# A change to a kernel

A Trainium2 kernel in Tile for eight cores. Each change is traced through the code before it is run; then its result is given, and at the end why.

## The inputs

From the reference program:

~~~python
D_MODEL = 1024
BATCH = 1
SEQ = 256
DEPTH = 1
HEAD_DIM = 64
FOX_HEADS = 6
DIL_CONFIGS = ((128, 1), (512, 4), (2048, 16))
DIL_HEADS_PER_GROUP = 2
DIL_GROUPS = len(DIL_CONFIGS)
DIL_HEADS = DIL_HEADS_PER_GROUP * DIL_GROUPS
MEM_HEADS = 4
MEM_LEN = 256
FOX_W = FOX_HEADS * HEAD_DIM
DIL_W = DIL_HEADS * HEAD_DIM
MEM_W = MEM_HEADS * HEAD_DIM
N_BRANCHES = 3
QBLK = 128
DBLK = 128
T5_BUCKETS = 32
T5_MAX_EXACT = T5_BUCKETS // 2
T5_MAX_DISTANCE = 2048
N_EXPERTS = 32
TOP_K = 4
D_FF_EXPERT = D_MODEL
SWIGLU_LIMIT = 7.0
SWIGLU_ALPHA = 1.702
EBLK = 128
LN_EPS = 1e-5
DEEPNORM_ALPHA = (2 * DEPTH) ** 0.25
DEEPNORM_BETA = (8 * DEPTH) ** -0.25
OFF_FOX_QKV = 0
OFF_FOX_F = OFF_FOX_QKV + 3 * FOX_W
OFF_DIL_QKV = OFF_FOX_F + FOX_HEADS
OFF_MEM_Q = OFF_DIL_QKV + 3 * DIL_W
OFF_GATES = OFF_MEM_Q + MEM_W
D_IN = OFF_GATES + N_BRANCHES * D_MODEL
kernel_name = 'hybrid_fox_dilated_mem_moe_block'
~~~

The reference program's inputs, by name, type and shape, before any split over the cores:

~~~text
x: bfloat16 [1, 256, 1024]
mem: bfloat16 [1, 256, 1024]
w_in: bfloat16 [1, 1024, 5638]
b_fgate: bfloat16 [1, 6]
t5_bias: bfloat16 [32, 6]
w_mem_kv: bfloat16 [1, 1024, 512]
w_br_fox: bfloat16 [1, 384, 1024]
w_br_dil: bfloat16 [1, 384, 1024]
w_br_mem: bfloat16 [1, 256, 1024]
w_out: bfloat16 [1, 1024, 1024]
ln1_g: bfloat16 [1, 1024]
ln1_b: bfloat16 [1, 1024]
w_router: bfloat16 [1, 1024, 32]
b_router: bfloat16 [1, 32]
w_exp_in: bfloat16 [1, 32, 1024, 2048]
b_exp_in: bfloat16 [1, 32, 2048]
w_exp_out: bfloat16 [1, 32, 1024, 1024]
b_exp_out: bfloat16 [1, 32, 1024]
ln2_g: bfloat16 [1, 1024]
ln2_b: bfloat16 [1, 1024]
~~~

## The kernel

This version passes the check below. Lines that stand in the diff are not repeated here, as marked.

~~~python
import math
import numpy as np
import ml_dtypes
from concourse import bass, mybir
BF = mybir.dt.bfloat16
F32 = mybir.dt.float32
ALU = mybir.AluOpType
ACT = mybir.ActivationFunctionType
AX = mybir.AxisListType
GROUPS = [list(range(8))]
NEG = -1.0e30
ALPHA = 2.0 ** 0.25
C = 64
AXES = ("core_a", "core_b", "hbm")
def input_shard_spec():
    return {
        "w_br_fox": (None, None, AXES),
        "w_br_dil": (None, None, AXES),
        "w_br_mem": (None, None, AXES),
        "w_out": (None, AXES, None),
        "w_exp_in": (None, AXES, None, None),
        "b_exp_in": (None, AXES, None),
        "w_exp_out": (None, AXES, None, None),
        "b_exp_out": (None, AXES, None),
    }
def _bucket(dist):
    d = np.asarray(dist, dtype=np.int32)
    nf = np.maximum(d, 16).astype(np.float32)
    large = 16 + (np.log(nf / np.float32(16)) / np.float32(math.log(2048 / 16)) * np.float32(16)).astype(np.int32)
    large = np.minimum(large, 31)
    return np.where(d < 16, d, large)
def _bias_tables():
    t = np.zeros((8, 33, 512), np.float32)
    i = np.arange(512)
    d = 255 - i
    for c in range(8):
        if c < 3:
            ok = d >= 0
        elif c < 6:
            dil = (1, 4, 16)[c - 3]
            ok = (d >= 0) & (d % dil == 0) & (d // dil <= 128)
            b = _bucket(np.clip(d, 0, None))
            for k in range(512):
                if ok[k]:
                    t[c, b[k], k] = 1.0
        else:
            ok = np.ones(512, bool)
        t[c, 32] = np.where(ok, 0.0, NEG)
    return t.astype(ml_dtypes.bfloat16)
def _consts():
    p = np.arange(128)
    ident = np.eye(128, dtype=np.float32)
    cols = [ident]
    cols.append(-(p[:, None] <= p[None, :]).astype(np.float32))
    cols.append((p[:, None] < p[None, :]).astype(np.float32))
    cols.append(ident[::-1])
    selz = np.zeros((128, 240), np.float32)
    selz[p, 112 + p % 16] = 1.0
    cols.append(selz)
    ct = (p // 64) * 16 + p % 16
    cols.append((ct[:, None] == ct[None, :]).astype(np.float32) / 1024.0)
    qs = np.zeros((128, 128), np.float32)
    for q in range(4):
        qs[q] = ((p // 16) % 4 == q)
    cols.append(qs)
    cols.append(np.tile(np.arange(1, C + 1, dtype=np.float32)[None], (128, 1)))
    return np.concatenate(cols, axis=1).astype(ml_dtypes.bfloat16)
def _percore():
    f = np.zeros((8, 128, 256), np.float32)
    for c in range(8):
        for t in range(16):
            f[c, 16 * c + t, 112 + t] = 1.0
        f[c, :, 240] = 1.0 if c < 3 else 0.0
        f[c, :, 241] = 1.0 if 3 <= c < 6 else 0.0
    return f.astype(ml_dtypes.bfloat16)
def kernel(tc, ins, outs):
    nc = tc.nc
    ET = mybir.EngineType
    with tc.manual_schedule(engines={ET.SP, ET.PE}):
        _body(tc, ins, outs)
def _body(tc, ins, outs):
    nc = tc.nc
    v, s, g, pe, sp = nc.vector, nc.scalar, nc.gpsimd, nc.tensor, nc.sync
    out = outs[0]
    x = ins["x"][0]
    mem = ins["mem"][0]
    w_in = ins["w_in"][0]
    w_mem = ins["w_mem_kv"][0]
    cst_d = nc.inline_tensor(_consts(), name="cst_tab")
    pc_d = nc.inline_tensor(_percore(), name="pc_tab")
    oht_d = nc.inline_tensor(_bias_tables(), name="oht_tab")
    NCST = cst_d.shape[1]
    per = tc.alloc_tile_pool(name="per", bufs=1)
    ex0 = tc.alloc_tile_pool(name="ex0", bufs=1)
# ... lines 95 to 102 stand in the diff
            tc.add_manual_dep(i.ins, big[-depth].ins.name,
                              mybir.DependencyInfo(mybir.DependencyClass.Sync, mybir.DependencyReason.DATA),
                              reason="bound the DMA backlog")
        big.append(i)
    def W(val, lo, hi):
        return nc.s_assert_within(val, lo, hi, skip_runtime_bounds_check_because="bounded by core index")
    x_sb = att.tile([128, 2, 1024], BF, name="x_sb")
    srct = att.tile([128, 2, 1024], BF, name="srct")
    cst = per.tile([128, NCST], BF, name="cst")
    xr = x.rearrange("(c p) d -> p c d", p=128)
    mr = mem.rearrange("(c p) d -> p c d", p=128)
    s.dma_start(out=cst[:], in_=cst_d[:, :])
    bound(sp.dma_start(out=x_sb[:], in_=xr), 5)
    ident = cst[:, 0:128]
    ntri = cst[:, 128:256]
    ustr = cst[:, 256:384]
    flip = cst[:, 384:512]
    selz = cst[:, 512:752]
    Lb = cst[:, 752:880]
    qsel = cst[0:4, 880:1008]
    iota1 = cst[:, 1008:1008 + C]
    pid = sp.partition_id()
    is3 = (pid >= 3)
    is6 = (pid >= 6)
    oht = att.tile([33, 512], BF, name="oht")
    tab = att.tile([33, 2], BF, name="tab")
    pc = att.tile([128, 256], BF, name="pc")
    wf = att.tile([128, 8, 2], BF, name="wf")
    bfg = att.tile([1, 2], BF, name="bfg")
    wq = att.tile([128, 8, 128], BF, name="wq")
    wk = att.tile([128, 8, 128], BF, name="wk")
    wv = att.tile([128, 8, 128], BF, name="wv")
# ... lines 135 to 141 stand in the diff
    lt6 = sp.snap(1 - is6)
    ge6 = sp.snap(is6 * 1)
    toff = W(sp.snap((pid - 3) * 2 * is3 * (1 - is6)), 0, 4)
    foff = W(sp.snap(1152 + pid * 2 * (1 - is3)), 1152, 1156)
# ... lines 146 to 179 stand in the diff
    w1v = ins["w_exp_in"][0]
    w2v = ins["w_exp_out"][0]
    def load_expert(pool, e):
        w1 = pool.tile([128, 8, 2048], BF, name=f"w1_{e}", tag=f"w1_{e % 3}")
        w2 = pool.tile([128, 8, 1024], BF, name=f"w2_{e}", tag=f"w2_{e % 3}")
        kk = 4 if e == 3 else 2
        dep = 3 if e == 3 else 4
        for nn in (0, 2, 1, 3):
            for k0 in range(0, 8, kk):
# ... lines 189 to 197 stand in the diff
    Wt[1] = load_expert(ex0, 1)
    LG = att.tile([128, 8, 8], F32, name="LG")
    OTA = att.tile([128, 8, 256], BF, name="OTA")
# ... lines 201 to 207 stand in the diff
        return cc.remote_dma_broadcast_einops(dst, srct_, remote_sem=S[i], **kw)
# ... lines 209 to 240 stand in the diff
        s.mul(hi[:], p_[:], scale)
        v.scalar_tensor_tensor(lo[:], in0=p_[:], scalar=scale, in1=hi[:], op0=ALU.mult, op1=ALU.subtract)
        return hi, lo
    p_ = ps([128, 256])
# ... lines 245 to 277 stand in the diff
                p_ = psc[h * 2 + hf]
# ... lines 279 to 294 stand in the diff
    for h in range(2):
        for hf in range(2):
            pe.matmul(psc[h * 2 + hf][:], lhsT=flip, rhs=B[:, h, 128 - 128 * hf:384 - 128 * hf], start=False, stop=False, skip_group_check=True)
    for hf in range(2):
        qs = slice(hf * 128, (hf + 1) * 128)
        for j, (qq, kk) in enumerate(((ql, kh_), (qh, kl), (qh, kh_))):
# ... lines 301 to 310 stand in the diff
    for i in range(4):
        if i % 2 == 0:
            v.tensor_scalar(Pb[:, i, :], P32[:, i, :], rden[:, i:i + 1], None, op0=ALU.mult)
        else:
            s.mul(Pb[:, i, :], P32[:, i, :], rden[:, i:i + 1])
    PT = att.tile([128, 2, 2, 256], BF, name="PT")
    oT = att.tile([128, 256], BF, name="oT")
    po = ps([128, 256])
    for h in range(2):
        p_ = ps([128, 2, 256], BF)
        for kc in range(2):
            for hf in range(2):
                pe.transpose(p_[:, kc, hf * 128:(hf + 1) * 128], Pb[:, h * 2 + hf, kc * 128:(kc + 1) * 128], ident)
        if h == 0:
            v.tensor_copy(PT[:, h], p_[:])
        else:
            s.copy(PT[:, h], p_[:])
    for h in range(2):
        for kc in range(2):
            pe.matmul(po[h * 64:(h + 1) * 64, :], lhsT=vv[:, kc, h * 64:(h + 1) * 64], rhs=PT[:, h, kc, :], start=kc == 0, stop=kc == 1)
    v.tensor_copy(oT[:], po[:])
    inc1 = send(1, OTA[:], oT[:], repeat="R p f -> S p R f")
    cc.wait_inc(S[0], inc0, acquire=[LG[:]])
    cc.wait_inc(S[1], inc1, acquire=[OTA[:]])
    gt = att.tile([128, 3, 256], F32, name="gt")
    for b in range(3):
        p_ = ps([128, 256])
# ... lines 338 to 361 stand in the diff
    v.tensor_tensor(M[:], in0=M[:], in1=LGv[:, 5, :, 0], op=ALU.min)
    dd = att.tile([128, 3, 4], F32, name="dd")
    v.tensor_sub(dd[:], M[:].unsqueeze(1).to_broadcast([128, 3, 4]), LGv[:, 3:6, :, 0])
    s.activation(dd[:], dd[:], ACT.Exp)
    v.tensor_mul(dd[:], dd[:], LGv[:, 3:6, :, 1])
    v.tensor_add(M[:], dd[:, 0, :], dd[:, 1, :])
    v.tensor_add(M[:], M[:], dd[:, 2, :])
    v.reciprocal(M[:], M[:])
    v.tensor_mul(dd[:], dd[:], M[:].unsqueeze(1).to_broadcast([128, 3, 4]))
    wb = att.tile([128, 3, 2, 2, 64], BF, name="wb")
    ddv = dd[:].rearrange("p g (h c) -> p g c h", h=2)
    for hf in range(2):
        v.tensor_copy(wb[:, :, hf], ddv[:, :, hf, :].unsqueeze(3).to_broadcast([128, 3, 2, 64]))
    WB = [ps([128, 2, 256], tag="c") for _ in range(2)]
    for gi in range(3):
        for hf in range(2):
            pe.matmul(WB[gi // 2][:, gi % 2, hf * 128:(hf + 1) * 128], lhsT=wb[:, gi, hf].rearrange("p h f -> p (h f)"), rhs=ident,
                      start=True, stop=True)
    OTs = att.tile([128, 3, 256], BF, name="OTs")
    for gi in range(3):
        v.tensor_tensor(OTs[:, gi, :], in0=OTA[:, 3 + gi, :], in1=WB[gi // 2][:, gi % 2, :], op=ALU.mult)
    tb = att.tile([128, 3, 256], F32, name="tb")
    for b, (r0, r1) in ((0, (0, 3)), (2, (6, 8)), (1, (3, 6))):
        p_ = ps([128, 256])
        for r_ in range(r0, r1):
            pe.matmul(p_[:], lhsT=wbr[:, r_, :], rhs=OTs[:, r_ - 3, :] if b == 1 else OTA[:, r_, :], start=r_ == r0, stop=r_ == r1 - 1)
        v.scalar_tensor_tensor(tb[:, b, :], in0=gt[:, b, :], scalar=1.0, in1=p_[:], op0=ALU.add, op1=ALU.mult)
    mg = att.tile([128, 256], BF, name="mg")
    v.tensor_add(tb[:, 0, :], tb[:, 0, :], tb[:, 2, :])
    v.tensor_add(mg[:], tb[:, 0, :], tb[:, 1, :])
    yp = att.tile([128, 2, 1024], BF, name="yp", tag="P32")
    for ch in range(2):
        for n in range(2):
            p_ = ps([128, 512])
            pe.matmul(p_[:], lhsT=mg[:, ch * 128:(ch + 1) * 128], rhs=wo[:, n * 512:(n + 1) * 512], start=True, stop=True)
            if n == 0:
                v.tensor_scalar(yp[:, ch, n * 512:(n + 1) * 512], p_[:], 0.5 / ALPHA, None, op0=ALU.mult)
# ... lines 399 to 464 stand in the diff
    v.scalar_tensor_tensor(gx[:, 32:64], in0=ee[:], scalar=sm[:], in1=gx[:, 0:32], op0=ALU.mult, op1=ALU.subtract)
    cc.wait_inc(S[3], inc, acquire=[H[:]])
    xchg(4, GA[:], gx[:], repeat="R (c t) f -> S (R t) c f", sizes={"c": 2})
    att.release()
    ex2 = tc.alloc_tile_pool(name="ex2", bufs=1, reuse_waits="tile")
    mo = tc.alloc_tile_pool(name="mo", bufs=1, reuse_waits="tile")
    Wt[2] = load_expert(ex2, 2)
    pid_v = v.partition_id()
    onesb = mo.tile([128, 128], BF, name="onesb")
    v.memset(onesb[:], 1.0)
    G4 = mo.tile([128, 2, 4], F32, name="G4")
    v.tensor_tensor(G4[:], in0=GA[:, :, bass.ds(pid_v * 4, 4)], in1=GA[:, :, bass.ds(pid_v * 4 + 32, 4)], op=ALU.add)
    mk = mo.tile([128, 2, 4], BF, name="mk")
    v.tensor_scalar(mk[:], G4[:], 0.0, None, op0=ALU.is_gt)
    pp = ps([128, 2, 4])
    pe.matmul(pp[:, 0, :], lhsT=ustr, rhs=mk[:, 0, :], start=True, stop=True)
    pe.matmul(pp[:, 1, :], lhsT=onesb[:], rhs=mk[:, 0, :], start=True, stop=False)
    pe.matmul(pp[:, 1, :], lhsT=ustr, rhs=mk[:, 1, :], start=False, stop=True)
    pm = mo.tile([128, 2, 4], F32, name="pm")
    v.scalar_tensor_tensor(pm[:], in0=pp[:], scalar=1.0, in1=mk[:], op0=ALU.add, op1=ALU.mult)
    D = mo.tile([128, 2, 4, C], BF, name="D")
    GD = mo.tile([128, 2, 4, 2, C], BF, name="GD")
    for ch in range(2):
        v.tensor_tensor(D[:, ch], in0=iota1.unsqueeze(1).to_broadcast([128, 4, C]),
                        in1=pm[:, ch, :].unsqueeze(2).to_broadcast([128, 4, C]), op=ALU.is_equal)
    xg = mo.tile([128, 4, 8, C], BF, name="xg")
    for ch in range(2):
        for dup in range(2):
            g.tensor_tensor(GD[:, ch, :, dup, :], in0=D[:, ch], in1=G4[:, ch, :].unsqueeze(2).to_broadcast([128, 4, C]), op=ALU.mult)
    g4b = mo.tile([128, 2, 4], BF, name="g4b")
    v.tensor_copy(g4b[:], G4[:])
    actb = mo.tile([128, 4, 8, C], BF, name="actb")
    Y = mo.tile([128, 4, 1024], BF, name="Y")
    GT = mo.tile([128, 4, 256], BF, name="GT")
    G4T = mo.tile([128, 256], BF, name="G4T")
    v.memset(G4T[:], 0.0)
    acc = [[None, None], [None, None]]
    yp2 = mo.tile([128, 2, 1024], BF, name="yp2")
    def combine(n, e):
        for ch in range(2):
            pe.matmul(acc[n][ch][:], lhsT=GT[:, e, ch * 128:(ch + 1) * 128], rhs=Y[:, e, n * 512:(n + 1) * 512],
                      start=False, stop=e == 3, skip_group_check=True)
    for e in range(4):
        if e == 3:
            Wt[3] = load_expert(ex0, 3)
        w1, w2 = Wt[e]
        for kq in range(2):
            p_ = ps([128, 4, C])
            for k4 in range(4):
                k = kq * 4 + k4
                for ch in range(2):
                    pe.matmul(p_[:, k4, :], lhsT=H[:, ch, k * 128:(k + 1) * 128], rhs=D[:, ch, e, :], start=ch == 0, stop=ch == 1)
            if kq == 0:
                v.tensor_copy(xg[:, e, 0:4, :], p_[:])
            else:
                s.copy(xg[:, e, 4:8, :], p_[:])
        for half in range(2):
            pg = ps([128, 4, C])
            pl_ = ps([128, 4, C])
            for dst, m0 in ((pg, half * 4), (pl_, half * 4 + 8)):
                for mi in range(4):
                    mm = m0 + mi
                    pe.matmul(dst[:, mi, :], lhsT=b1[:, mm * 128:(mm + 1) * 128], rhs=ident[:, e:e + 1].to_broadcast([128, C]),
                              start=True, stop=False)
                    for k in range(8):
                        pe.matmul(dst[:, mi, :], lhsT=w1[:, k, mm * 128:(mm + 1) * 128], rhs=xg[:, e, k, :],
                                  start=False, stop=k == 7)
            gg = mo.tile([128, 4 * C], F32, name="gg", tag="gg", bufs=2)
            ll = mo.tile([128, 4 * C], F32, name="ll", tag="ll", bufs=2)
            th = mo.tile([128, 4 * C], F32, name="th", tag="th", bufs=2)
            v.tensor_scalar(gg[:], pg[:].rearrange("p a c -> p (a c)"), 7.0, 0.5, op0=ALU.min, op1=ALU.mult)
            s.activation(th[:], gg[:], ACT.Tanh, scale=1.702)
            v.tensor_scalar(ll[:], pl_[:].rearrange("p a c -> p (a c)"), 7.0, -7.0, op0=ALU.min, op1=ALU.max)
            v.scalar_tensor_tensor(th[:], in0=th[:], scalar=1.0, in1=gg[:], op0=ALU.add, op1=ALU.mult)
            v.scalar_tensor_tensor(actb[:, e, half * 4:half * 4 + 4, :].rearrange("p a c -> p (a c)"), in0=ll[:], scalar=1.0, in1=th[:],
                                   op0=ALU.add, op1=ALU.mult)
        if e == 0:
            p_ = ps([128, 4, 256], BF)
            for e_ in range(4):
                for ch in range(2):
                    pe.transpose(p_[:, e_, ch * 128:(ch + 1) * 128], GD[:, ch, e_].rearrange("p d c -> p (d c)"), ident)
            v.tensor_copy(GT[:, 0:2], p_[:, 0:2])
            s.copy(GT[:, 2:4], p_[:, 2:4])
            p_ = ps([4, 256], BF)
            for ch in range(2):
                pe.transpose(p_[:, ch * 128:(ch + 1) * 128], g4b[:, ch, :], ident)
            v.tensor_copy(G4T[0:4, :], p_[:])
        if e == 0:
            for n in range(2):
                for ch in range(2):
                    acc[n][ch] = ps([128, 512], tag="c")
# ... lines 556 to 569 stand in the diff
                s.copy(Y[:, e, n * 512:(n + 1) * 512], py[:])
            if e == 3:
                combine(n, e)
                v.tensor_scalar(yp2[:, 0, n * 512:(n + 1) * 512], acc[n][0][:], 1.0 / ALPHA, None, op0=ALU.mult)
                s.mul(yp2[:, 1, n * 512:(n + 1) * 512], acc[n][1][:], 1.0 / ALPHA)
                xchg(5 + n, YR[:, :, n * 512:(n + 1) * 512], yp2[:, :, n * 512:(n + 1) * 512],
                     rearrange="R (S t) c f -> S (R t) c f", sizes={"t": 16})
# ... lines 577 to 599 stand in the diff
    psA.release()
    ex0.release()
    per.release()
~~~

## The check

Each version is built for the chip and then run in the instruction-level simulator with its race detector on. The run must end, and the outputs must be finite and agree with the reference within bounds. A version can fail by a data race, a semaphore race, a deadlock, NaN or inf, wrong values, a read of memory that it has not written, or a refusal by the build. The simulator fills memory that was never written with NaN and refuses most reads of bytes that still belong to an earlier tile. Tile gives a tile its slot at its first write; tiles of one tag take their slots in the order in which the code first writes them, while other ready work may be reordered; a deadlock over slots is found when the kernel is built. The race detector takes semaphore waits and drains, with what follows from them, as order. Queue order serves between TensorE's matmuls and transposes, except in the row-tile case below; on another engine it does not order a compute instruction's write after an earlier compute instruction's read, whatever the distance. It also counts as data races, when nothing orders them, two engines on one PSUM bank and 32-partition quadrant, reads included; two matmuls from different row tiles of one tiling mode into one bank and quadrant; and two Pool instructions in which different Q7 cores both read or both write the same 16 partitions, the cores being counted from each operand's start partition. A wait on an engine's compute instruction covers its earlier compute instructions. Most reads of SBUF or PSUM bytes last written under another tensor's name are refused, padding included.

## Change 1, to the kernel above

~~~diff
--- before.py
+++ after.py
@@ -95,8 +95,8 @@
     att = tc.alloc_tile_pool(name="att", bufs=1)
     psA = tc.alloc_tile_pool(name="psA", bufs=1, space=bass.MemoryType.PSUM)
     drm = tc.alloc_tile_pool(name="drm", bufs=1, space=bass.MemoryType.DRAM)
-    def ps(shape, dt=F32, tag="b"):
-        return psA.tile(shape, dt, tag=tag, bufs=4, name=tag)
+    def ps(shape, dt=F32, tag="b", bufs=None):
+        return psA.tile(shape, dt, tag=tag, bufs={"b": 3, "c": 4, "w": 1}[tag], name=tag)
     big = []
     def bound(i, depth):
         if len(big) >= depth:
@@ -135,7 +135,24 @@
     wg = att.tile([128, 8, 3, 128], BF, name="wg")
     wbr = att.tile([128, 8, 128], BF, name="wbr")
     wo = att.tile([128, 1024], BF, name="wo")
+    B = att.tile([128, 2, 384], BF, name="B")
+    vec = att.tile([2, 512], BF, name="vec")
+    vd = drm.tile([2, 512], BF, name="vd")
+    vdap = vd[:]
+    br = per.tile([128, 32], BF, name="br")
+    b1 = per.tile([128, 2048], BF, name="b1")
+    b2 = per.tile([128, 1024], BF, name="b2")
     v.memset(tab[:], 1.0)
+    v.memset(oht[:], 0.0)
+    v.memset(wf[:], 0.0)
+    g.memset(srct[:], 0.0)
+    g.memset(B[:], 0.0)
+    v.memset(br[:], 0.0)
+    v.memset(b1[:], 0.0)
+    v.memset(b2[:], 0.0)
+    ldum = per.tile([128, 1], F32, name="ldum")
+    v.memset(ldum[:], 1.0)
+    s.activation(ldum[:], ldum[:], ACT.Ln)
     qoff = W(sp.snap(pid * 128 + is3 * (1158 - 384) + is6 * (2310 - 1158 - 384)), 0, 2438)
     koff = W(sp.snap(qoff * (1 - is6)), 0, 1414)
     moff = W(sp.snap((pid - 6) * is6 * 128), 0, 128)
@@ -146,34 +163,63 @@
     boff = W(sp.snap(pid * 2 * (1 - is3)), 0, 4)
     def kp(ap):
         return ap.rearrange("(k p) n -> p k n", p=128)
-    sp.dma_start(out=oht[:], in_=oht_d[bass.ds(pid, 1), :, :].rearrange("o p n -> (o p) n"))
+    def on6(dst, sr):
+        return sp.dma_start(out=dst, in_=sr, cond=(ge6 != 0))
+    def on0(dst, sr, a_):
+        b_ = sp.dma_start(out=dst, in_=sr, cond=(lt6 != 0))
+        tc.declare_no_dep(b_.ins, a_.ins, reason="one of the two runs")
+        bound(b_, 4)
+    sp.dma_start(out=oht[:], in_=oht_d[bass.ds(pid, 1), :, :].rearrange("o p n -> (o p) n"), cond=(lt6 != 0))
     sp.dma_start(out=tab[0:32, :], in_=ins["t5_bias"][:, bass.ds(toff, 2)])
-    bound(sp.dma_start(out=wq[:], in_=kp(w_in[:, bass.ds(qoff, 128)])), 5)
-    sp.dma_start(out=wf[:], in_=kp(w_in[:, bass.ds(foff, 2)]))
+    bound(sp.dma_start(out=wq[:], in_=kp(w_in[:, bass.ds(qoff, 128)])), 4)
+    sp.dma_start(out=wf[:], in_=kp(w_in[:, bass.ds(foff, 2)]), cond=(lt6 != 0))
     sp.dma_start(out=bfg[:], in_=ins["b_fgate"][:, bass.ds(boff, 2)])
+    bound(sp.dma_start(out=srct[:], in_=mr, cond=(ge6 != 0)), 4)
+    wka = on6(wk[:], kp(w_mem[:, bass.ds(moff, 128)]))
+    wva = on6(wv[:], kp(w_mem[:, bass.ds(moff + 256, 128)]))
+    on0(wk[:], kp(w_in[:, bass.ds(koff + 384, 128)]), wka)
+    XS = att.tile([128, 2, 8, 256], BF, name="XS")
+    xT = XS[:, 0]
+    selp = pe.snap(pe.partition_id() >= 6)
+    selp = W(selp, 0, 1)
+    sTk = [XS[:, bass.ds(selp, 1), k, :].rearrange("p o n -> p (o n)") for k in range(8)]
+    def transp(dst, sr):
+        for q in range(2):
+            p_ = ps([128, 4, 256], BF)
+            for kk in range(4):
+                for ch in range(2):
+                    pe.transpose(p_[:, kk, ch * 128:(ch + 1) * 128], sr[:, ch, (q * 4 + kk) * 128:(q * 4 + kk + 1) * 128], ident)
+            if q == 0:
+                v.tensor_copy(dst[:, q * 4:q * 4 + 4, :], p_[:])
+            else:
+                s.copy(dst[:, q * 4:q * 4 + 4, :], p_[:])
+    ones = att.tile([128, 128], BF, name="ones")
+    v.memset(ones[:], 1.0)
+    nones = att.tile([128, 128], BF, name="nones")
+    v.memset(nones[:], -1.0)
+    def warm(n):
+        for _ in range(n):
+            pw = ps([128, 256], tag="w", bufs=1)
+            pe.matmul(pw[:], lhsT=ident, rhs=cst[:, 0:256], start=True, stop=True)
+    transp(XS[:, 0], x_sb)
+    pt = ps([2, 512], tag="c")
+    pe.matmul(pt[:], lhsT=tab[:], rhs=oht[:], start=True, stop=True)
+    v.tensor_copy(vec[:], pt[:])
+    sp.dma_start(out=vd[:], in_=vec[:])
+    on0(wv[:], kp(w_in[:, bass.ds(koff + 768, 128)]), wva)
     sp.dma_start(out=pc[:], in_=pc_d[bass.ds(pid, 1), :, :].rearrange("o p n -> (o p) n"))
-    sp.dma_start(out=srct[:], in_=mr, cond=(ge6 != 0))
-    bound(sp.dma_start(out=srct[:], in_=xr, cond=(lt6 != 0)), 5)
-    sp.dma_start(out=wk[:], in_=kp(w_mem[:, bass.ds(moff, 128)]), cond=(ge6 != 0))
-    bound(sp.dma_start(out=wk[:], in_=kp(w_in[:, bass.ds(koff + 384, 128)]), cond=(lt6 != 0)), 5)
-    sp.dma_start(out=wv[:], in_=kp(w_mem[:, bass.ds(moff + 256, 128)]), cond=(ge6 != 0))
-    bound(sp.dma_start(out=wv[:], in_=kp(w_in[:, bass.ds(koff + 768, 128)]), cond=(lt6 != 0)), 5)
     for b in range(3):
-        bound(sp.dma_start(out=wg[:, :, b, :], in_=kp(w_in[:, bass.ds(pid * 128 + 2566 + b * 1024, 128)])), 5)
+        bound(sp.dma_start(out=wg[:, :, b, :], in_=kp(w_in[:, bass.ds(pid * 128 + 2566 + b * 1024, 128)])), 4)
+        if b == 0:
+            sp.dma_start(out=B[:], in_=bass.AP(vdap.tensor, vdap.offset, [[1, 128], [512, 2], [1, 384]]), cond=(lt6 != 0))
     for nm_, h0, nh in (("w_br_fox", 0, 3), ("w_br_dil", 3, 3), ("w_br_mem", 6, 2)):
         bound(sp.dma_start(out=wbr[:, h0:h0 + nh, :], in_=ins[nm_][0].rearrange("(h p) n -> p h n", p=128)), 5)
     bound(sp.dma_start(out=wo[:], in_=ins["w_out"][0]), 5)
     lnq = per.tile([4, 4, 256], BF, name="lnq")
     for i, nm_ in enumerate(("ln1_g", "ln1_b", "ln2_g", "ln2_b")):
         g.dma_start(out=lnq[:, i, :], in_=ins[nm_][0].rearrange("(q f) -> q f", q=4))
-    wr = per.tile([128, 8, 32], BF, name="wr")
-    g.dma_start(out=wr[:], in_=kp(ins["w_router"][0]))
-    br = per.tile([128, 32], BF, name="br")
-    b1 = per.tile([128, 2048], BF, name="b1")
-    b2 = per.tile([128, 1024], BF, name="b2")
-    g.memset(br[:], 0.0)
-    g.memset(b1[:], 0.0)
-    g.memset(b2[:], 0.0)
+    wr = per.tile([128, 4, 64], BF, name="wr")
+    g.dma_start(out=wr[:], in_=ins["w_router"][0].rearrange("(q p j) n -> p q (j n)", q=4, j=2))
     g.dma_start(out=br[0:1, :], in_=ins["b_router"][:, :])
     g.dma_start(out=b1[0:4, :], in_=ins["b_exp_in"][0])
     g.dma_start(out=b2[0:4, :], in_=ins["b_exp_out"][0])
@@ -189,9 +235,11 @@
                 bound(sp.dma_start(out=w1[:, k0:k0 + kk, nn * 512:(nn + 1) * 512],
                                    in_=kp(w1v[e, k0 * 128:(k0 + kk) * 128, nn * 512:(nn + 1) * 512])), dep)
         for n in range(2):
-            for k0 in range(0, 8, kk):
+            k0 = 0
+            for kk in ((4, 2, 1, 1) if e == 3 and n == 1 else (4, 4) if e == 3 else (2, 2, 2, 2)):
                 bound(sp.dma_start(out=w2[:, k0:k0 + kk, n * 512:(n + 1) * 512],
                                    in_=kp(w2v[e, k0 * 128:(k0 + kk) * 128, n * 512:(n + 1) * 512])), dep)
+                k0 += kk
         return w1, w2
     Wt = {}
     Wt[0] = load_expert(ex0, 0)
@@ -201,7 +249,7 @@
     YR = per.tile([128, 2, 1024], BF, name="YR")
     H = per.tile([128, 2, 1024], BF, name="H")
     GA = per.tile([128, 2, 64], BF, name="GA")
-    cctx = tc.collective(replica_groups=GROUPS, shared_outs=[LG[:], OTA[:], YR[:], H[:], GA[:]], sems=9)
+    cctx = tc.collective(replica_groups=GROUPS, shared_outs=[LG[:], OTA[:], YR[:], H[:], GA[:]], sems=11)
     cc = cctx.__enter__()
     S = cc.sems
     def send(i, dst, srct_, **kw):
@@ -209,32 +257,6 @@
     def xchg(i, dst, srct_, **kw):
         inc = send(i, dst, srct_, **kw)
         cc.wait_inc(S[i], inc, acquire=[dst])
-    xT = att.tile([128, 8, 256], BF, name="xT")
-    sT = att.tile([128, 8, 256], BF, name="sT")
-    def transp(dst, sr):
-        for q in range(2):
-            p_ = ps([128, 4, 256], BF)
-            for kk in range(4):
-                for ch in range(2):
-                    pe.transpose(p_[:, kk, ch * 128:(ch + 1) * 128], sr[:, ch, (q * 4 + kk) * 128:(q * 4 + kk + 1) * 128], ident)
-            if q == 0:
-                v.tensor_copy(dst[:, q * 4:q * 4 + 4, :], p_[:])
-            else:
-                s.copy(dst[:, q * 4:q * 4 + 4, :], p_[:])
-    ones = att.tile([128, 128], BF, name="ones")
-    v.memset(ones[:], 1.0)
-    nones = att.tile([128, 128], BF, name="nones")
-    v.memset(nones[:], -1.0)
-    transp(xT, x_sb)
-    pt = ps([2, 512], tag="c")
-    pe.matmul(pt[:], lhsT=tab[:], rhs=oht[:], start=True, stop=True)
-    vec = att.tile([2, 512], BF, name="vec")
-    v.tensor_copy(vec[:], pt[:])
-    vd = drm.tile([2, 512], BF, name="vd")
-    g.dma_start(out=vd[:], in_=vec[:])
-    B = att.tile([128, 2, 384], BF, name="B")
-    vdap = vd[:]
-    g.dma_start(out=B[:], in_=bass.AP(vdap.tensor, vdap.offset, [[1, 128], [512, 2], [1, 384]]))
     def hilo(name, p_, scale):
         hi = att.tile([128, 256], BF, name=name + "h")
         lo = att.tile([128, 256], BF, name=name + "l")
@@ -245,33 +267,37 @@
     for k in range(8):
         pe.matmul(p_[:], lhsT=wq[:, k, :], rhs=xT[:, k, :], start=k == 0, stop=k == 7)
     qh, ql = hilo("q", p_, 0.125)
-    p_ = ps([128, 2, 2])
+    pf = ps([128, 2, 2])
     for ch in range(2):
         for k in range(8):
-            pe.matmul(p_[:, ch, :], lhsT=xT[:, k, ch * 128:(ch + 1) * 128], rhs=wf[:, k, :], start=k == 0, stop=False)
-        pe.matmul(p_[:, ch, :], lhsT=ones[0:1, :], rhs=bfg[:], start=False, stop=True)
+            pe.matmul(pf[:, ch, :], lhsT=xT[:, k, ch * 128:(ch + 1) * 128], rhs=wf[:, k, :], start=k == 0, stop=False)
+        pe.matmul(pf[:, ch, :], lhsT=ones[0:1, :], rhs=bfg[:], start=False, stop=True)
+    transp(XS[:, 1], srct)
     fz = att.tile([128, 4], F32, name="fz")
-    v.tensor_copy(fz[:], p_[:].rearrange("p a b -> p (a b)"))
+    v.tensor_copy(fz[:], pf[:].rearrange("p a b -> p (a b)"))
+    fa = att.tile([128, 4], F32, name="fa")
+    fe = att.tile([128, 4], F32, name="fe")
+    v.tensor_scalar(fa[:], fz[:], -1.0, None, op0=ALU.mult)
+    v.tensor_tensor(fa[:], in0=fa[:], in1=fz[:], op=ALU.min)
+    s.activation(fe[:], fa[:], ACT.Exp)
+    s.activation(fa[:], fe[:], ACT.Ln, bias=1.0)
     flg = att.tile([128, 2], F32, name="flg")
     v.tensor_copy(flg[:], pc[:, 240:242])
-    fa = att.tile([128, 4], F32, name="fa")
-    fe = att.tile([128, 4], F32, name="fe")
-    s.activation(fa[:], fz[:], ACT.Abs)
-    s.activation(fe[:], fa[:], ACT.Exp, scale=-1.0)
-    s.activation(fa[:], fe[:], ACT.Ln, bias=1.0)
     lf = att.tile([128, 4], F32, name="lf")
     v.scalar_tensor_tensor(lf[:], in0=fz[:], scalar=0.0, in1=fa[:], op0=ALU.min, op1=ALU.subtract)
     v.tensor_scalar(lf[:], lf[:], flg[:, 0:1], None, op0=ALU.mult)
-    lfs = att.tile([128, 3, 4], BF, name="lfs")
-    for i in range(3):
-        v.tensor_copy(lfs[:, i, :], lf[:])
-        if i < 2:
-            v.tensor_sub(lf[:], lf[:], lfs[:, i, :])
-    lfb = att.tile([128, 12, 128], BF, name="lfb")
-    v.tensor_copy(lfb[:], lfs[:].rearrange("p a b -> p (a b)").unsqueeze(2).to_broadcast([128, 12, 128]))
+    lfs = att.tile([128, 2, 4], BF, name="lfs")
+    lfb = att.tile([128, 8, 128], BF, name="lfb")
+    v.tensor_copy(lfs[:, 0, :], lf[:])
+    s.copy(lfb[:, 0:4], lfs[:, 0, :].unsqueeze(2).to_broadcast([128, 4, 128]))
+    v.tensor_sub(lfs[:, 1, :], lf[:], lfs[:, 0, :])
+    v.tensor_copy(lfb[:, 4:8], lfs[:, 1, :].unsqueeze(2).to_broadcast([128, 4, 128]))
     psc = [ps([128, 256], tag="c") for _ in range(4)]
-    transp(sT, srct)
-    for i in range(3):
+    pk = ps([128, 256])
+    for k in range(8):
+        pe.matmul(pk[:], lhsT=wk[:, k, :], rhs=sTk[k], start=k == 0, stop=k == 7)
+    kh_, kl = hilo("k", pk, 1.0)
+    for i in range(2):
         for h in range(2):
             l0, l1 = lfb[:, i * 4 + h, :], lfb[:, i * 4 + 2 + h, :]
             for hf in range(2):
@@ -279,16 +305,6 @@
                 pe.matmul(p_[:, 0:128], lhsT=l0, rhs=ntri, start=i == 0, stop=False, skip_group_check=True)
                 pe.matmul(p_[:, 128:256], lhsT=l0, rhs=nones[:], start=False, stop=False, skip_group_check=True)
                 pe.matmul(p_[:, 128:256], lhsT=l1, rhs=ntri, start=False, stop=False, skip_group_check=True)
-    pk = ps([128, 256])
-    for k in range(8):
-        pe.matmul(pk[:], lhsT=wk[:, k, :], rhs=sT[:, k, :], start=k == 0, stop=k == 7)
-    kh_, kl = hilo("k", pk, 1.0)
-    pv = ps([128, 2, 128])
-    for ch in range(2):
-        for k in range(8):
-            pe.matmul(pv[:, ch, :], lhsT=sT[:, k, ch * 128:(ch + 1) * 128], rhs=wv[:, k, :], start=k == 0, stop=k == 7)
-    vv = att.tile([128, 2, 128], BF, name="vv")
-    v.tensor_copy(vv[:], pv[:])
     st = att.tile([128, 8], F32, name="st")
     stv = st[:].rearrange("p (i two) -> p i two", two=2)
     P32 = att.tile([128, 4, 256], F32, name="P32")
@@ -301,10 +317,16 @@
             for h in range(2):
                 hs = slice(h * 64, (h + 1) * 64)
                 pe.matmul(psc[h * 2 + hf][:], lhsT=qq[hs, qs], rhs=kk[hs, :], start=False, stop=j == 2, skip_group_check=True)
+    pv = ps([128, 2, 128])
+    for ch in range(2):
+        for k in range(8):
+            pe.matmul(pv[:, ch, :], lhsT=sTk[k][:, ch * 128:(ch + 1) * 128], rhs=wv[:, k, :], start=k == 0, stop=k == 7)
+    vv = att.tile([128, 2, 128], BF, name="vv")
     for i in (0, 2, 1, 3):
         v.reduce_max(stv[:, i, 0:1], psc[i][:], axis=AX.X, negate=True)
         s.activation(P32[:, i, :], psc[i][:], ACT.Exp, bias=stv[:, i, 0:1], accum_out=stv[:, i, 1:2])
     inc0 = send(0, LG[:], st[:], repeat="R p f -> S p R f")
+    v.tensor_copy(vv[:], pv[:])
     rden = att.tile([128, 4], F32, name="rden")
     v.reciprocal(rden[:], stv[:, :, 1])
     Pb = att.tile([128, 4, 256], BF, name="Pb")
@@ -338,24 +360,6 @@
         for k in range(8):
             pe.matmul(p_[:], lhsT=wg[:, k, b, :], rhs=xT[:, k, :], start=k == 0, stop=k == 7)
         s.activation(gt[:, b, :], p_[:], ACT.Tanh, scale=0.5)
-    lnp = per.tile([128, 4, 256], BF, name="lnp")
-    for i in range(2):
-        p_ = ps([128, 2, 256])
-        pe.matmul(p_[:], lhsT=qsel, rhs=lnq[:, i * 2:i * 2 + 2, :], start=True, stop=True)
-        s.copy(lnp[:, i * 2:i * 2 + 2, :], p_[:])
-    pr1 = ps([128, 256])
-    for j in range(8):
-        pe.matmul(pr1[:], lhsT=pc[:, 112 - 16 * j:240 - 16 * j], rhs=x_sb[:, j // 4, (j % 4) * 256:(j % 4 + 1) * 256],
-                  start=j == 0, stop=False, skip_group_check=True)
-    L32 = per.tile([128, 128], F32, name="L32")
-    v.tensor_copy(L32[:], Lb)
-    nL32 = per.tile([128, 128], F32, name="nL32")
-    v.tensor_scalar(nL32[:], Lb, -1.0, None, op0=ALU.mult)
-    mhalf = per.tile([128, 1], F32, name="mhalf")
-    v.memset(mhalf[:], -0.5)
-    epsr = per.tile([128, 3], F32, name="epsr")
-    v.memset(epsr[:], 0.0)
-    v.memset(epsr[:, 1:2], 256.0 * 1e-5 / (ALPHA * ALPHA))
     LGv = LG[:].rearrange("p r (i two) -> p r i two", two=2)
     M = att.tile([128, 4], F32, name="M")
     v.tensor_tensor(M[:], in0=LGv[:, 3, :, 0], in1=LGv[:, 4, :, 0], op=ALU.min)
@@ -399,66 +403,86 @@
             else:
                 s.mul(yp[:, ch, n * 512:(n + 1) * 512], p_[:], 0.5 / ALPHA)
     xchg(2, YR[:], yp[:], rearrange="R (S t) c f -> S (R t) c f", sizes={"t": 16})
-    def ln_stats_start(i):
-        p_ = ps([128, 3])
+    lnp = per.tile([128, 4, 256], BF, name="lnp")
+    for i in range(2):
+        p_ = ps([128, 2, 256])
+        pe.matmul(p_[:], lhsT=qsel, rhs=lnq[:, i * 2:i * 2 + 2, :], start=True, stop=True)
+        s.copy(lnp[:, i * 2:i * 2 + 2, :], p_[:])
+    pr1 = [ps([128, 128], tag="c") for _ in range(2)]
+    for j in range(8):
+        for z in range(2):
+            pe.matmul(pr1[z][:], lhsT=pc[:, 112 - 16 * j:240 - 16 * j], rhs=x_sb[:, j // 4, (j % 4) * 256 + z * 128:(j % 4) * 256 + z * 128 + 128],
+                      start=j == 0, stop=False, skip_group_check=True)
+    L32 = per.tile([128, 128], F32, name="L32")
+    v.tensor_copy(L32[:], Lb)
+    mhalf = per.tile([128, 1], F32, name="mhalf")
+    v.memset(mhalf[:], -0.5)
+    epsr = per.tile([128, 2], F32, name="epsr")
+    v.memset(epsr[:], 0.0)
+    v.memset(epsr[:, 1:2], 256.0 * 1e-5 / (ALPHA * ALPHA))
+    def ln_stats_start():
+        p_ = ps([128, 2], tag="c")
         pe.matmul(p_[:], lhsT=L32[:], rhs=epsr[:], start=True, stop=False, skip_group_check=True)
         return p_
-    def layer_norm(i, pr, pst):
-        st2 = per.tile([128, 2], F32, name="st2", tag="st2", bufs=2)
-        sq = per.tile([128, 256], F32, name="sq", tag="sq")
+    def layer_norm(i, pr, pst, outt):
+        st2 = per.tile([128, 2, 2], F32, name="st2", tag="st2", bufs=2)
+        sq = per.tile([128, 2, 128], F32, name="sq", tag="sq")
         mvs = per.tile([128, 2], F32, name="mvs", tag="mvs", bufs=2)
         hpre = per.tile([128, 256], F32, name="hpre", tag="hpre")
-        s.activation(sq[:], pr[:], ACT.Square, accum_out=st2[:, 1:2])
-        v.reduce_sum(st2[:, 0:1], pr[:], axis=AX.X)
-        pe.matmul(pst[:, 2:3], lhsT=nL32[:], rhs=st2[:, 0:1], start=False, stop=False, skip_group_check=True)
-        pe.matmul(pst[:, 0:2], lhsT=L32[:], rhs=st2[:], start=False, stop=True, skip_group_check=True)
-        mean = per.tile([128, 3], F32, name="mean", tag="mean", bufs=2)
+        for z in range(2):
+            s.activation(sq[:, z], pr[z][:], ACT.Square, accum_out=st2[:, z, 1:2])
+            v.reduce_sum(st2[:, 1 - z, 0:1], pr[1 - z][:], axis=AX.X)
+        for z in range(2):
+            pe.matmul(pst[:], lhsT=L32[:], rhs=st2[:, z], start=False, stop=z == 1, skip_group_check=True)
+        mean = per.tile([128, 2], F32, name="mean", tag="mean", bufs=2)
         v.tensor_copy(mean[:], pst[:])
-        v.scalar_tensor_tensor(mvs[:, 0:1], in0=mean[:, 0:1], scalar=mean[:, 2:3], in1=mean[:, 1:2], op0=ALU.mult, op1=ALU.add)
+        v.scalar_tensor_tensor(mvs[:, 0:1], in0=mean[:, 0:1], scalar=mean[:, 0:1], in1=mean[:, 1:2], op0=ALU.mult, op1=ALU.subtract, reverse1=True)
         g.tensor_tensor(mvs[:, 1:2], in0=mvs[:, 0:1], in1=mhalf[:], op=ALU.pow)
-        v.scalar_tensor_tensor(hpre[:], in0=pr[:], scalar=mean[:, 0:1], in1=lnp[:, 2 * i, :], op0=ALU.subtract, op1=ALU.mult)
+        for z in range(2):
+            zz = slice(z * 128, (z + 1) * 128)
+            v.scalar_tensor_tensor(hpre[:, zz], in0=pr[z][:], scalar=mean[:, 0:1], in1=lnp[:, 2 * i, zz], op0=ALU.subtract, op1=ALU.mult)
+        v.scalar_tensor_tensor(outt, in0=hpre[:], scalar=mvs[:, 1:2], in1=lnp[:, 2 * i + 1, :], op0=ALU.mult, op1=ALU.add)
         return hpre, mvs[:, 1:2]
-    pst1 = ln_stats_start(0)
+    pst1 = ln_stats_start()
     for j in range(8):
-        pe.matmul(pr1[:], lhsT=selz[:, 112 - 16 * j:240 - 16 * j], rhs=YR[:, j // 4, (j % 4) * 256:(j % 4 + 1) * 256],
-                  start=False, stop=j == 7, skip_group_check=True)
-    hpre, rstd = layer_norm(0, pr1, pst1)
+        for z in range(2):
+            pe.matmul(pr1[z][:], lhsT=selz[:, 112 - 16 * j:240 - 16 * j], rhs=YR[:, j // 4, (j % 4) * 256 + z * 128:(j % 4) * 256 + z * 128 + 128],
+                      start=False, stop=j == 7, skip_group_check=True)
     hp = per.tile([128, 256], BF, name="hp")
     hlo = per.tile([128, 256], BF, name="hlo")
     h32 = per.tile([128, 256], F32, name="h32")
-    v.scalar_tensor_tensor(hp[:], in0=hpre[:], scalar=rstd, in1=lnp[:, 1, :], op0=ALU.mult, op1=ALU.add)
+    hpre, rstd = layer_norm(0, pr1, pst1, hp[:])
     inc = 0
     for c in range(2):
         inc += send(3, H[:, c, :], hp[c * 64:(c + 1) * 64, :], repeat="R (q t) f -> S (R t) (q f)", sizes={"t": 16})
     v.scalar_tensor_tensor(h32[:], in0=hpre[:], scalar=rstd, in1=lnp[:, 1, :], op0=ALU.mult, op1=ALU.add)
     v.tensor_sub(hlo[:], h32[:], hp[:])
-    pT = ps([128, 4, 128], BF)
+    pT = [ps([128, 2, 128], BF) for _ in range(2)]
     for i, hh in enumerate((hp, hlo)):
         for j in range(2):
-            pe.transpose(pT[:, i * 2 + j, :], hh[:, j * 128:(j + 1) * 128], ident)
+            pe.transpose(pT[i][:, j, :], hh[:, j::2], ident)
     hT = per.tile([128, 4, 128], BF, name="hT")
-    for i in range(4):
-        o_ = hT[:, i, :].rearrange("p (q c t) -> p q c t", c=2, q=4)
-        i_ = pT[:, i, :].rearrange("p (c q t) -> p q c t", c=2, q=4)
-        if i % 2 == 0:
-            v.tensor_copy(o_, i_)
-        else:
-            s.copy(o_, i_)
+    for i in range(2):
+        for j in range(2):
+            o_ = hT[:, i * 2 + j, :].rearrange("p (q c t) -> p q c t", c=2, q=4)
+            i_ = pT[i][:, j, :].rearrange("p (c q t) -> p q c t", c=2, q=4)
+            if i == 0:
+                v.tensor_copy(o_, i_)
+            else:
+                s.copy(o_, i_)
     pl = ps([32, 32])
     pe.matmul(pl[:], lhsT=ones[:, 0:32], rhs=br[:], start=True, stop=False)
     for i in range(2):
         for k in range(8):
-            pe.matmul(pl[:], lhsT=hT[:, i * 2 + k % 2, (k // 2) * 32:(k // 2) * 32 + 32], rhs=wr[:, k, :], start=False, stop=i == 1 and k == 7)
+            pe.matmul(pl[:], lhsT=hT[:, i * 2 + k % 2, (k // 2) * 32:(k // 2) * 32 + 32], rhs=wr[:, k // 2, (k % 2) * 32:(k % 2) * 32 + 32], start=False, stop=i == 1 and k == 7)
     m8 = per.tile([32, 8], F32, name="m8")
-    lg = per.tile([32, 32], F32, name="lg")
-    v.tensor_copy(lg[:], pl[:])
-    v.max(m8[:], lg[:])
+    v.max(m8[:], pl[:])
     nm1 = per.tile([32, 1], F32, name="nm1")
     v.tensor_scalar(nm1[:], m8[:, 0:1], -1.0, None, op0=ALU.mult)
     ee = per.tile([32, 32], F32, name="ee")
-    s.activation(ee[:], lg[:], ACT.Exp, bias=nm1[:])
+    s.activation(ee[:], pl[:], ACT.Exp, bias=nm1[:])
     sm = per.tile([32, 1], F32, name="sm")
-    v.scalar_tensor_tensor(ee[:], in0=lg[:], scalar=m8[:, 3:4], in1=ee[:], op0=ALU.is_ge, op1=ALU.mult, accum_out=sm[:])
+    v.scalar_tensor_tensor(ee[:], in0=pl[:], scalar=m8[:, 3:4], in1=ee[:], op0=ALU.is_ge, op1=ALU.mult, accum_out=sm[:])
     v.reciprocal(sm[:], sm[:])
     gx = per.tile([32, 64], BF, name="gx")
     v.tensor_scalar(gx[:, 0:32], ee[:], sm[:], None, op0=ALU.mult)
@@ -556,14 +580,23 @@
                     pe.matmul(acc[n][ch][:], lhsT=G4T[:, ch * 128:(ch + 1) * 128], rhs=b2[:, n * 512:(n + 1) * 512],
                               start=True, stop=False, skip_group_check=True)
         for n in range(2):
-            py = ps([128, 512])
+            if e < 3:
+                py = ps([128, 512], tag="w" if n == 0 else "b")
+                pys = [py[:, 0:256], py[:, 256:512]]
+            else:
+                pys = [ps([128, 256], tag="w")[:], ps([128, 256])[:]]
             for k in range(8):
                 p0 = (k % 2) * C
-                pe.matmul(py[p0:p0 + C, :], lhsT=actb[:, e, k, :], rhs=w2[:, k, n * 512:(n + 1) * 512], start=k < 2, stop=k >= 6,
-                          skip_group_check=True)
+                if e < 3:
+                    pe.matmul(py[p0:p0 + C, :], lhsT=actb[:, e, k, :], rhs=w2[:, k, n * 512:(n + 1) * 512], start=k < 2, stop=k >= 6,
+                              skip_group_check=True)
+                else:
+                    for z in range(2):
+                        pe.matmul(pys[z][p0:p0 + C, :], lhsT=actb[:, e, k, :], rhs=w2[:, k, n * 512 + z * 256:n * 512 + z * 256 + 256],
+                                  start=k < 2, stop=k >= 6, skip_group_check=True)
             if e == 3:
-                v.tensor_copy(Y[:, e, n * 512:n * 512 + 256], py[:, 0:256])
-                s.copy(Y[:, e, n * 512 + 256:(n + 1) * 512], py[:, 256:512])
+                v.tensor_copy(Y[:, e, n * 512:n * 512 + 256], pys[0])
+                s.copy(Y[:, e, n * 512 + 256:(n + 1) * 512], pys[1])
             elif n == 0:
                 v.tensor_copy(Y[:, e, n * 512:(n + 1) * 512], py[:])
             else:
@@ -577,23 +610,30 @@
         if e < 3:
             for n in range(2):
                 combine(n, e)
-    pr2 = ps([128, 256])
-    pst2 = ln_stats_start(1)
-    pe.matmul(pr2[:], lhsT=ident, rhs=hp[:], start=True, stop=False, skip_group_check=True)
-    pe.matmul(pr2[:], lhsT=ident, rhs=hlo[:], start=False, stop=False, skip_group_check=True)
+    pr2 = [ps([128, 128]) for _ in range(2)]
+    for i, hh in enumerate((hp, hlo)):
+        for z in range(2):
+            pe.matmul(pr2[z][:], lhsT=ident, rhs=hh[:, z * 128:(z + 1) * 128], start=i == 0, stop=False, skip_group_check=True)
     order = [j for j in range(8) if j % 4 < 2] + [j for j in range(8) if j % 4 >= 2]
     for i, j in enumerate(order):
-        pe.matmul(pr2[:], lhsT=selz[:, 112 - 16 * j:240 - 16 * j], rhs=YR[:, j // 4, (j % 4) * 256:(j % 4 + 1) * 256],
-                  start=False, stop=i == 7, skip_group_check=True)
-    hpre, rstd = layer_norm(1, pr2, pst2)
+        for z in range(2):
+            pe.matmul(pr2[z][:], lhsT=selz[:, 112 - 16 * j:240 - 16 * j], rhs=YR[:, j // 4, (j % 4) * 256 + z * 128:(j % 4) * 256 + z * 128 + 128],
+                      start=False, stop=i == 7, skip_group_check=True)
+    pst2 = ln_stats_start()
     fo = mo.tile([128, 256], BF, name="fo")
-    v.scalar_tensor_tensor(fo[:], in0=hpre[:], scalar=rstd, in1=lnp[:, 3, :], op0=ALU.mult, op1=ALU.add)
-    incs = [send(7 + c, H[:, c, :], fo[c * 64:(c + 1) * 64, :], repeat="R (q t) f -> S (R t) (q f)", sizes={"t": 16}) for c in range(2)]
-    for c in range(2):
-        cc.wait_inc(S[7 + c], incs[c], acquire=[H[:, c, :]])
+    layer_norm(1, pr2, pst2, fo[:])
+    incs = []
+    for z in range(4):
+        c, u = z // 2, z % 2
+        incs.append(send(7 + z, H[:, c, u * 512:(u + 1) * 512], fo[c * 64 + u * 32:c * 64 + u * 32 + 32, :],
+                         repeat="R (q t) f -> S (R t) (q f)", sizes={"t": 16}))
+    for z in range(4):
+        c, u = z // 2, z % 2
+        cc.wait_inc(S[7 + z], incs[z], acquire=[H[:, c, u * 512:(u + 1) * 512]])
     cctx.__exit__(None, None, None)
-    for c in range(2):
-        sp.dma_start(out=out[0, c * 128:(c + 1) * 128, :], in_=H[:, c, :])
+    for z in range(4):
+        c, u = z // 2, z % 2
+        sp.dma_start(out=out[0, c * 128:(c + 1) * 128, u * 512:(u + 1) * 512], in_=H[:, c, u * 512:(u + 1) * 512])
     mo.release()
     ex2.release()
     drm.release()
~~~

### Trace

1. Hunks in order.
 - PSUM helper: tags "b" 3, "c" 4, "w" 1.
 - Early tiles and memsets: B, vec, vd, br, b1, b2 move up; oht, wf, srct, B are zeroed; dummy Ln on ldum.
 - Loads: oht, wf, srct, B conditional; wk/wv pairs through `on6`/`on0` with `declare_no_dep`; XS replaces xT and sT, with a PE register selecting the half; vd and B loads move to SP; wr is [128, 4, 64].
 - load_expert: w2 pieces (4,2,1,1) for e=3, n=1.
 - sems 9 to 11.
 - Forget gate: abs through min, two splits instead of three, lfb [128,8,128].
 - pk before the lf matmuls, pv after the scores.
 - Layer norm: two PSUM halves, pst of two columns, `reverse1`; strided transposes; pl read directly.
 - Experts: py on tag "w"/"b", split at e=3.
 - Tail: four sends on S[7..10], four output DMAs.

2. PSUM totals: 3+4+1 = 8 slots, one bank each, 8 banks per partition. It fits. `warm` is defined and never called in a printed line, so "w" first appears as py in the expert loop.

3. Do three "b" slots lock anywhere? PE runs in written order. The q product takes a slot, pf a second, `transp(XS[:, 1], srct)` the third and then the one that hilo frees; hilo waits only on the q matmuls. pf is freed by the fz copy, which waits on nothing later. po is first written after both PT tiles, which are copied out. In the experts, xg's p_, pg and pl_ are each emptied by DVE/ACT before a later tile needs the slot. pT takes two and pl the third. No consumer waits on a later PE instruction that needs a "b" slot.

4. Tag "c": pt, then four psc (the fourth reuses pt's slot after the vec copy), WB 2, pr1 2, pst1 1 (reuses a freed slot), acc 4, pst2. pst2 is first written after the pr2 matmuls over YR, which follow both xchg 5 and 6, which follow the reads of all four acc. It can be met.

5. Does SP wait in a circle? `sp.dma_start(out=vd[:], in_=vec[:])` needs pt, which needs x_sb, cst, tab, oht, all earlier DMAs (cst on ACT's queue). PE before pt holds only `transp(XS[:, 0], x_sb)` and the register snap. The B load then waits on vd and the Pool memset. `bound` waits only on older DMAs. No cycle.

6. Who writes the conditional tiles on each core? Cores 6, 7: oht is zero; the old table there was zero in every row (`ok` all ones gives 0.0 in row 32, no one-hot), so vec is 0 and B zero by memset. wf zero leaves fz at the bias, later multiplied by flg = 0. Cores 0 to 5: srct is zero, so XS[:,1] is finite and written, and selp = 0 reads XS[:,0]. Cores 6, 7 read XS[:,1] from mem. No byte is read unwritten.

7. Are wk and wv ordered against their readers? `on6` writes first, `on0` second, and the write-write edge is removed as "one of the two runs". ge6 and lt6 are complements (`1 - is6`, `is6 * 1`), so only one write happens per core. The question is whether the wk matmul still waits on `wka` on cores 6 and 7, since the skipped DMA completes without data and the Trainium skill's DMA page says two DMAs through one engine are not ordered. The removed edge is between the two DMAs only; the matmul's own read-after-write edge to each is not declared away. Whether the tracker keeps the first writer once a second covers it cannot be seen; this is a remaining doubt, not a finding.

8. XS index: `XS[:, bass.ds(selp, 1), k, :]` is [128,1,256], flattened to [128,256]; selp is in 0..1. Both halves are written before the pk matmuls in PE order and by tracked copies. lhsT slices of 128 columns stay inside. Legal shapes.

9. Forget gate: fa = min(-z, z) = -|z|, exp, ln(1+e), lf = min(z,0) - that: the same value. lfb rows 0..3 from split 0, 4..7 from split 1; i=1, h=1 reads rows 5 and 7, the last being 7. `start=i == 0` on columns 0:128 clears the bank's bits, so 128:256 overwrites on its first matmul. Two bf16 terms leave about 2^-17 relative error, small.

10. Layer norm. z=0: ACT squares pr[0], DVE sums pr[1] into st2[:,1,0]; z=1 the reverse. Separate "c" banks for pr1, separate "b" banks for pr2, and Tile serialises the same-bank pairs of ACT and DVE within each tile. All four st2 cells are written. pst = eps part + z=0 + z=1; epsr gives 4·256·eps/α²/1024 = eps/α². `reverse1` turns mean² - E into E - mean², positive for pow(-0.5). Two halves of hpre cover 256 columns.

11. Router: `hh[:, j::2]` picks columns 2p+j, the last 255, in bounds. wr row is q·256 + 2p + j, at wr[p, q, j·32+n]. The matmul pairs hT[i·2+k%2, block k//2] with wr[k//2, k%2]; hp quarter q carries columns q·256. k=7: q=3, j=1. It agrees. v.max, ACT Exp and the final scalar_tensor_tensor on pl follow one another through nm1 and ee, so the bank never has two readers; each DVE instruction takes one PSUM tensor.

12. Experts. n=0 uses "w", n=1 "b". For e=3, pys[z] are two banks; each covers rows 0:64 and 64:128 with start at k=0,1 and stop at k=6,7. These are column tiles, not row tiles (128 contraction rows), so sharing a bank is allowed. DVE and ACT then read different banks. w2 pieces sum to 8; k0 advances 0,4,6,7.

13. Tail: fo rows c·64+u·32, 32 of them, q=2, t=16 give 8·16 = 128 partitions and 2·256 = 512 columns into H[:, c, u·512]. S index 10 is below 11, one send per semaphore. Remote writes into H need every core's yp2, sent after its last xg read of H, so those reads are ordered.

14. Space: XS equals xT plus sT, lfb shrinks by 1 KiB, lnp and H unchanged, nL32 and lg go. ldum is tiny. No growth worth summing.

15. Weighing: values, slots, bounds and semaphores all close. The riskiest new access is the wk/wv read behind the undeclared pair; the edge removed by `declare_no_dep(b_.ins, a_.ins, ...)` names only the two DMAs, leaving the reader's edges. The forecast is a pass, with a race on wk the likeliest alternative.

Verdict before the run: it passes the check (chance of passing: 77 in 100).

### Result

The version failed with a data race.

~~~text
concourse.bass_interp.WorkerRaceCondition: Worker process crashed during simulation: 7 (exit code 1), 8 (exit code 1)
Worker 7 raised bass_rust.RaceCondition: Single-core race (core 6)
READ(wk_123) without proper synchronization with prior op WRITE(wk_123) that updates DMAHW0_88 to 32, but this READ only waited on DMAHW0_88 >= 16. The prior op is SDMA packets on HWDGE queue of SP (qSPDynamicHW) engines 0,1,2,3,4,5,6,7,8,9,10,11,12,13,14,15 (#5 on engine 0).
Prior Instruction I-151 :  SP DMACopy wait:S[DMAHW0_88]>=16 out=[dt.bfloat16@wk_123_set:[[1024, 128], [128, 8], [1, 128]], R64[SP_bcreg0_lo:SP_bcreg0_hi]] in=[dt.bfloat16@w_mem_kv_set:R[SP_tmp_2979][[512, 128], [65536, 8], [1, 128]], R64[SP_bcreg0_lo:SP_bcreg0_hi]] queue=qSPDynamicHW mode=Copy oob_is_err=False cce_op=AluOpType.bypass single_packet=False ant_dge_precooked=True  update:S[DMAHW0_88]+=16 layer=timed_kernel
Current Instruction I-1949 :  PE Ldweights wait:S[DMAHW2_88]>=32 in=[dt.bfloat16@wk_123_set:[[1024, 128], [1, 128]]] tile_size=(128, 128) tile_position=(0, 0)  layer=timed_kernel
Prior Instruction Traceback:
File "kernel.py", line 80, in kernel
_body(tc, ins, outs)
File "kernel.py", line 178, in _body
wka = on6(wk[:], kp(w_mem[:, bass.ds(moff, 128)]))
File "kernel.py", line 167, in on6
return sp.dma_start(out=dst, in_=sr, cond=(ge6 != 0))
Current Instruction Traceback:
File "kernel.py", line 80, in kernel
_body(tc, ins, outs)
File "kernel.py", line 298, in _body
pe.matmul(pk[:], lhsT=wk[:, k, :], rhs=sTk[k], start=k == 0, stop=k == 7)
~~~

## Trying a fix

On core 6 the Ldweights of the `pk` matmul reads `wk` after waiting only for DMAHW2_88 >= 32, while `wka`, the `on6` copy from `w_mem_kv`, is I-151 and raises DMAHW0_88 to 32. Both copies cover all of `wk`, and `on0` is written second. The wait shows that the reader was tied to the later writer alone, so `wka` could reach it only through the write-after-write edge between the copies. The new `declare_no_dep` line removed that edge; exclusive conditions do not restore it, because cores 6 and 7 run exactly the write that nobody awaits. `wva` and `wv` have the same gap. A repair must order each first copy before its readers. Restoring the edge in `on0` serves both tiles and every Ldweights; a manual edge per matmul might miss some.

~~~diff
--- before.py
+++ after.py
@@ -168,5 +168,4 @@
     def on0(dst, sr, a_):
         b_ = sp.dma_start(out=dst, in_=sr, cond=(lt6 != 0))
-        tc.declare_no_dep(b_.ins, a_.ins, reason="one of the two runs")
         bound(b_, 4)
     sp.dma_start(out=oht[:], in_=oht_d[bass.ds(pid, 1), :, :].rearrange("o p n -> (o p) n"), cond=(lt6 != 0))
~~~

Each `on0` copy again waits for its `on6` copy, so a reader that waits for the second has both behind it, as with the pairs of the passing kernel. SP now holds its queue at `on0`, but `wka` and `wva` are older and need nothing issued later, so no cycle arises. No tile or semaphore of the collective is added. The remaining risk is another fault in the large change that the early race hid, in the layer norm or the split tail. Chance of passing: 82 in 100.

The patched version passed the check.

The run confirms that the restored edge clears the race; `wv`, mended by the same line, was not tested alone, and the patched version was not run on a chip. It cures the fault with more order than needed: SP, on every core, holds `on0` and the loads behind it until `on6` completes, which is the order that the change had dropped. Sync edges that make the first `pk` matmul wait for `wka` and the first `pv` matmul for `wva` would be narrower. "After waiting only for DMAHW2_88 >= 32": the message also grants DMAHW0_88 >= 16, one DMA's count short of the 32 that `wka` raises. That DMAHW2_88 >= 32 is the count of the `on0` copy is inferred from the code; the message does not name its setter.

## Why change 1 failed

The rule, as the message bears out: a reader is given a wait for the last write that covers its bytes, and an earlier full write that has no edge of its own or other order to the reader reaches it only through the order between the two writes. Before the change Tile's own write-write edge supplied that order on `wk` and `wv`.

A chip is exposed too: the Trainium skill's DMA page says that only the full semaphore count shows that the data has landed, and that DMAs do not complete in the order in which an engine issues them. Stale `wk` on cores 6 and 7 is possible there; not run.

The trace in hindsight. Step 7 went to the right place and asked the right question, then left it open: "The removed edge is between the two DMAs only; the matmul's own read-after-write edge to each is not declared away." That assumed, unchecked, a reader edge to both writers; the reader had none to `wka`. Step 15 then closed the risk with the same assumption.

The printed code pointed the other way. `on0` writes the same full `wk[:]` as `on6`, so a record of last writers would hold `on0` in place of `wka`. No printed line names an edge from the matmul to `wka`, so the doubt should have weighed far more than the 77 in 100 allowed.

To carry over. When a change declares two conditional writes of one tile independent, check that every reader is still ordered after each of them, by an edge of its own or through an order that remains, since its order after the first may have come only through the removed write-write edge.
